# A change to a kernel

A Trainium2 kernel in Tile for eight cores. Each change is traced through the code before it is run; then its result is given, and at the end why.

## The inputs

From the reference program:

~~~python
D_MODEL = 1024
BATCH = 1
SEQ = 512
DEPTH = 1
HEAD_DIM = 64
N_FOX_HEADS = 8
N_SB_HEADS = 8
FOX_WIDTH = N_FOX_HEADS * HEAD_DIM
SB_WIDTH = N_SB_HEADS * HEAD_DIM
IN_COLS = 3 * FOX_WIDTH + N_FOX_HEADS + 3 * SB_WIDTH + 2 * D_MODEL
D_FF = 2816
CONV_WIDTH = 3
Q_BLOCK = 128
LN_EPS = 1e-5
N_MOD = 6
DEEPNORM_ALPHA = (2.0 * DEPTH) ** 0.25
DEEPNORM_BETA = (8.0 * DEPTH) ** -0.25
ATTN_SCALE = HEAD_DIM ** -0.5
kernel_name = "fox_stickbreak_gated_hybrid_deepnorm_adaln"
_drawn_inputs = setup_float32
def setup_float32(seed: int = 0) -> dict:
    key = jax.random.key(0)
    ks = jax.random.split(key, 17)
    f32 = jnp.float32
    d = D_MODEL
    nrm = lambda k, shape, s: jax.random.normal(k, shape, f32) * s
    return {
        "x": nrm(ks[0], (BATCH, SEQ, d), 1.0),
        "c": nrm(ks[1], (BATCH, d), 1.0),
        "w_ada": nrm(ks[2], (d, N_MOD * d), 0.1 * d ** -0.5),
        "b_ada": nrm(ks[3], (N_MOD * d,), 0.01),
        "w_in": nrm(ks[4], (d, IN_COLS), d ** -0.5),
        "b_forget": jnp.linspace(1.0, 5.0, N_FOX_HEADS, dtype=f32) + nrm(ks[5], (N_FOX_HEADS,), 0.1),
        "w_fox_proj": nrm(ks[6], (FOX_WIDTH, d), FOX_WIDTH ** -0.5),
        "w_sb_proj": nrm(ks[7], (SB_WIDTH, d), SB_WIDTH ** -0.5),
        "w_o": nrm(ks[8], (d, d), DEEPNORM_BETA * d ** -0.5),
        "ln1_g": 1.0 + nrm(ks[9], (d,), 0.02),
        "ln1_b": nrm(ks[10], (d,), 0.02),
        "w_up": nrm(ks[11], (d, 2 * D_FF), d ** -0.5),
        "conv_w": nrm(ks[12], (CONV_WIDTH, 2 * D_FF), CONV_WIDTH ** -0.5),
        "conv_b": nrm(ks[13], (2 * D_FF,), 0.01),
        "w_down": nrm(ks[14], (D_FF, d), DEEPNORM_BETA * D_FF ** -0.5),
        "ln2_g": 1.0 + nrm(ks[15], (d,), 0.02),
        "ln2_b": nrm(ks[16], (d,), 0.02),
    }
def setup_float32(seed=0):
    import zlib
    import numpy as np
    out = dict(_drawn_inputs(seed))
    spreads = {}
    factors = {'b_ada': 6.635,
     'ln1_g': 2.728,
     'ln1_b': 2.798,
     'conv_b': 8.0,
     'ln2_g': 2.859,
     'ln2_b': 2.858}
    for name, (base, spread) in spreads.items():
        noise = np.random.default_rng([zlib.crc32(name.encode()), seed]).standard_normal(out[name].shape)
        drawn = base * np.exp(spread * noise) if base else spread * noise
        out[name] = __import__('jax').numpy.asarray(drawn.astype(out[name].dtype))
    for name, factor in factors.items():
        out[name] = (out[name] * factor).astype(out[name].dtype)
    return out
def setup_inputs():
    return {k: jnp.asarray(v).astype(jnp.bfloat16) for k, v in setup_float32(0).items()}
~~~

## The kernel

This version passes the check below.

~~~python
import concourse.bass as bass
import concourse.tile as tile
from concourse import mybir
BF = mybir.dt.bfloat16
F32 = mybir.dt.float32
A = mybir.AluOpType
AF = mybir.ActivationFunctionType
X = mybir.AxisListType.X
G = [list(range(8))]
ALPHA = 2.0 ** 0.25
EPS = 1e-5
BIG = 1e30
KT = [(0, 128), (128, 128), (256, 96)]
def input_shard_spec():
    return {}
def kernel(tc, ins, outs):
    nc = tc.nc
    with (
        tc.sbuf_pool(name="sb", bufs=1) as pool,
        tc.psum_pool(name="ps", bufs=8) as pp,
        tc.tile_pool(name="dr", bufs=1, space=bass.MemoryType.DRAM) as dpool,
        tc.manual_schedule(),
    ):
        body(tc, nc, ins, outs, pool, pp, dpool)
def body(tc, nc, ins, outs, pool, pp, dpool):
    x, w_ada, w_in, w_up = ins["x"], ins["w_ada"], ins["w_in"], ins["w_up"]
    def T(shape, dt, name, tag=None):
        return pool.tile(shape, dt, name=name, tag=tag or name)
    def P(name, dt=F32, shape=(128, 512)):
        return pp.tile(list(shape), dt, tag="ps", name=name)
    def block(outs_, n):
        return tc.collective(replica_groups=G, shared_outs=outs_, sems=n)
    def gather(dst, src, pat):
        with block([dst], 1) as cc:
            inc = cc.remote_dma_broadcast_einops(dst, src, remote_sem=cc.sems[0], repeat=pat)
            cc.wait_inc(cc.sems[0], inc, acquire=[dst])
    pid = nc.partition_id()
    sp, act, pl, ve, te = nc.sync, nc.scalar, nc.gpsimd, nc.vector, nc.tensor
    DEP = mybir.DependencyInfo(mybir.DependencyClass.Sync, mybir.DependencyReason.DATA)
    dmas = []
    def late(out, in_, back=4):
        i = sp.dma_start(out=out, in_=in_)
        if len(dmas) >= back:
            tc.add_manual_dep(i.ins, dmas[-back].ins.name, DEP, reason="load window")
        dmas.append(i)
        return i
    c1 = T([128, 1], BF, "c1")
    act.dma_start(out=c1[:], in_=ins["c"][0, bass.ds(pid * 128, 128)].unsqueeze(1))
    wada = T([128, 2048], BF, "wada")
    sp.dma_start(out=wada[:], in_=w_ada[bass.ds(pid * 128, 128), 0:2048])
    b16 = T([16, 128], BF, "b16")
    act.dma_start(out=b16[:], in_=ins["b_ada"][0:2048].rearrange("(k p) -> k p", p=128))
    xt = T([128, 4, 1024], BF, "xt", "b0")
    for t in range(4):
        (sp if t < 2 else act).dma_start(out=xt[:, t, :], in_=x[0, t * 128:(t + 1) * 128, :])
    nc.scalar.preload_act_table_set("sigmoid_and_others")
    wqk = T([128, 8, 4, 64], BF, "wqk")
    wvf = T([128, 8, 129], BF, "wvf")
    wg = T([128, 8, 256], BF, "wg")
    def wsl(off, n, mul):
        return w_in[:, bass.ds(pid * mul + off, n)].rearrange("(k p) c -> p k c", p=128)
    ident = T([128, 128], BF, "ident")
    pl.memset(ident[:], 0.0)
    pl.affine_select(ident[:], ident[:], [[-1, 128]], A.not_equal, 1.0, 0, 1)
    ones = T([128, 512], BF, "ones")
    ve.memset(ones[:], 1.0)
    epst = T([128, 1], F32, "epst")
    ve.memset(epst[:], EPS)
    id8 = T([16, 16], BF, "id8")
    ve.tensor_scalar(id8[:], ident[0:16, 0:16], 0.125, None, op0=A.mult)
    crow = T([8, 128], BF, "crow")
    pl.dma_start(out=crow[:], in_=ins["c"][0, :].rearrange("(k p) -> k p", p=128))
    cwr = T([8, 352], BF, "cwr")
    for j in range(2):
        pl.dma_start(out=cwr[4 * j:4 * j + 3, :], in_=ins["conv_w"][:, bass.ds(pid * 352 + 2816 * j, 352)])
        pl.dma_start(out=cwr[4 * j + 3:4 * j + 4, :], in_=ins["conv_b"][bass.ds(pid * 352 + 2816 * j, 352)].unsqueeze(0))
    bfor = T([1, 1], BF, "bfor")
    pl.dma_start(out=bfor[:], in_=ins["b_forget"][bass.ds(pid, 1)].unsqueeze(0))
    brow = T([4, 128], BF, "brow")
    pl.dma_start(out=brow[:], in_=ins["b_ada"][bass.ds(pid * 512 + 2048, 512)].rearrange("(k p) -> k p", p=128))
    mfox = T([128, 128], BF, "mfox")
    pl.memset(mfox[:], 0.0)
    pl.affine_select(mfox[:], mfox[:], [[-1, 128]], A.is_ge, BIG, 0, 1)
    msb = T([128, 128], BF, "msb")
    pl.memset(msb[:], 0.0)
    pl.affine_select(msb[:], msb[:], [[-1, 128]], A.is_gt, BIG, 0, 1)
    pair = T([128, 4, 32], F32, "pair")
    npair = T([128, 4, 32], F32, "npair")
    for a in range(4):
        s = slice(32 * a, 32 * a + 32)
        ve.tensor_scalar(pair[s], ident[s, s].unsqueeze(1).to_broadcast([32, 4, 32]), 1.0 / 1024, None, op0=A.mult)
    ve.tensor_scalar(npair[:], pair[:], -1.0, None, op0=A.mult)
    sel2 = T([4, 2, 64], BF, "sel2")
    for jj in range(2):
        for h2 in range(2):
            ve.tensor_copy(sel2[:, jj, 32 * h2:32 * h2 + 32], ident[0:4, 2 * h2 + jj:2 * h2 + jj + 1].to_broadcast([4, 32]))
    tsel = T([128, 2, 32], BF, "tsel")
    t16 = T([128, 16], F32, "t16")
    ve.tensor_reduce(t16[:], ident[:].rearrange("p (r q) -> p q r", q=16), axis=X, op=A.add)
    for j in range(2):
        ve.tensor_copy(tsel[:, j, j::2], t16[:])
        ve.memset(tsel[:, j, 1 - j::2], 0.0)
    TtA = T([128, 387], F32, "TtA")
    TtB = [T([128, 385], F32, "TtB0"), T([128, 513], F32, "TtB1")]
    for tl, col in ((TtA, 128), (TtA, 385), (TtB[0], 384), (TtB[1], 512)):
        ve.memset(tl[:, col:col + 1], 1.0)
    def busy(ps, n):
        for w in range(n):
            te.matmul(ps[:], lhsT=ident[:], rhs=ones[:], start=True, stop=True)
    warm = P("warm")
    busy(warm, 10)
    mps = P("mps")
    te.matmul(mps[:, 0:16], lhsT=b16[:], rhs=id8[:], start=True, stop=False)
    for j in range(16):
        te.matmul(mps[:, j:j + 1], lhsT=wada[:, j * 128:(j + 1) * 128], rhs=c1[:], start=False, stop=(j == 15))
    mcol = T([128, 16], F32, "mcol")
    mc = ve.tensor_copy(mcol[:], mps[:, 0:16])
    md = T([128, 8, 16], F32, "md")
    gather(md[:], mcol[:], "R p f -> S p R f")
    wdma = []
    for n, (dst, src) in enumerate((
            (wqk[:, :, 0, :], wsl(0, 64, 64)), (wqk[:, :, 1, :], wsl(1544, 64, 64)),
            (wqk[:, :, 2, :], wsl(512, 64, 64)), (wqk[:, :, 3, :], wsl(2056, 64, 64)),
            (wvf[:, :, 128:129], wsl(1536, 1, 1)))):
        i = sp.dma_start(out=dst, in_=src)
        wdma.append(i)
    late(wvf[:, :, 0:64], wsl(1024, 64, 64))
    late(wvf[:, :, 64:128], wsl(2568, 64, 64))
    for j in range(2):
        late(wg[:, 4 * j:4 * j + 4, :], wsl(3080, 256, 256)[:, 4 * j:4 * j + 4, :])
    U0 = T([128, 512], BF, "U0")
    pl.memset(U0[:], 1.0)
    pl.affine_select(U0[:], U0[:], [[1, 512]], A.is_ge, 0.0, 0, -1)
    sel = T([4, 128], BF, "sel")
    pl.memset(sel[:], 1.0)
    pl.affine_select(sel[:], sel[:], [[1, 128]], A.is_ge, 0.0, 0, -32)
    pl.affine_select(sel[:], sel[:], [[-1, 128]], A.is_ge, 0.0, 31, 32)
    hb = [T([128, 2, 514], BF, f"hb{t}") for t in range(3)]
    for t in range(3):
        pl.memset(hb[t][:, :, 0:2], 0.0)
    wadr = T([128, 8, 512], BF, "wadr", "b3")
    wadr_src = w_ada[:, bass.ds(pid * 512 + 2048, 512)].rearrange("(k p) c -> p k c", p=128)
    for j in range(4):
        late(wadr[:, 2 * j:2 * j + 2, :], wadr_src[:, 2 * j:2 * j + 2, :])
    wp = T([128, 2, 4, 1024], BF, "wp")
    for j in range(2):
        for b, nm in enumerate(("w_fox_proj", "w_sb_proj")):
            late(wp[64 * j:64 * j + 64, b], ins[nm][256 * j:256 * j + 256, :].rearrange("(q a) c -> q a c", a=4))
    xo = T([128, 2, 256], BF, "xo")
    xos = x[0, :, :].rearrange("(g q) c -> q g c", g=2)[bass.ds(pid * 32, 32)]
    for h in range(4):
        pl.dma_start(out=xo[32 * h:32 * h + 32], in_=xos[:, :, 256 * h:256 * h + 256])
    gR = T([4, 4, 256], BF, "gR")
    for m, nm in enumerate(("ln1_g", "ln1_b", "ln2_g", "ln2_b")):
        pl.dma_start(out=gR[:, m, :], in_=ins[nm][:].rearrange("(h c) -> h c", h=4))
    uT = T([128, 8, 512], BF, "uT", "b2")
    xps = [P("xps", BF, [128, 1024]) for kk in range(4)]
    for t in range(4):
        for k in range(8):
            o = (k % 2) * 512 + t * 128
            i = te.transpose(xps[k // 2][:, o:o + 128], xt[:, t, k * 128:k * 128 + 128], ident[:])
        if t == 2:
            xtr = i
    tc.add_manual_dep(wdma[1].ins, mc.ins.name, DEP, reason="exchange first")
    tc.add_manual_dep(wdma[2].ins, xtr.ins.name, DEP, reason="exchange first")
    cps = P("cps", BF, [128, 1024])
    te.transpose(cps[:, 0:8], crow[:], ident[0:8, 0:8])
    for t, (o, m) in enumerate(KT):
        te.transpose(cps[0:m, 8 + t * 8:16 + t * 8], cwr[:, o:o + m], ident[0:8, 0:8])
    cT = T([128, 8], BF, "cT")
    cwc = T([128, 3, 8], F32, "cwc")
    act.copy(cT[:], cps[:, 0:8])
    act.copy(cwc[:, 0:2, :], cps[:, 8:24].rearrange("p (a b) -> p a b", a=2))
    act.copy(cwc[0:96, 2, :], cps[0:96, 24:32])
    pq, pk = P("pq"), P("pk")
    busy(pq, 4)
    ms = T([128, 16], F32, "ms")
    ve.tensor_reduce(ms[:], md[:].rearrange("p r f -> p f r"), axis=X, op=A.add)
    ve.tensor_scalar(ms[:, 8:16], ms[:, 8:16], 1.0, None, op0=A.add)
    for k in (0, 2, 1, 3, 4, 5, 7, 6):
        src = xps[k // 2][:, (k % 2) * 512:(k % 2) * 512 + 512]
        if k in (2, 3, 7):
            act.activation(uT[:, k, :], src, AF.Identity, bias=ms[:, k:k + 1], scale=ms[:, 8 + k:9 + k])
        else:
            ve.tensor_scalar(uT[:, k, :], src, ms[:, 8 + k:9 + k], ms[:, k:k + 1], op0=A.mult, op1=A.add)
    ks = (0, 2, 1, 3, 4, 5, 7, 6)
    cnt = [0, 0]
    for w in (0, 0, 0, 0, 1, 1, 0, 1, 1, 0, 1, 0, 1, 0, 1, 1):
        n = cnt[w]
        cnt[w] += 1
        k = ks[n]
        te.matmul((pq, pk)[w][:], lhsT=wqk[:, k, 2 * w:2 * w + 2, :].rearrange("p a b -> p (a b)"), rhs=uT[:, k, :], start=(n == 0), stop=(n == 7))
    Q = T([128, 512], BF, "Q")
    K = T([128, 512], BF, "K")
    for a in range(2):
        act.activation(Q[:, 256 * a:256 * a + 256], pq[:, 256 * a:256 * a + 256], AF.Copy, scale=-0.125)
        ve.tensor_copy(K[:, 256 * a:256 * a + 256], pk[:, 256 * a:256 * a + 256])
    az = T([128, 4], F32, "az")
    lf = T([128, 4], F32, "lf")
    lhi = T([128, 4], BF, "lhi")
    llo = T([128, 4], BF, "llo")
    cumB = T([128, 512], F32, "cumB")
    gps = {}
    zA = P("zA")
    zB = [P("zB0"), P("zB1")]
    offA = [(0, 0, 128), (1, 128, 256)]
    def zmm(ps, o, i, half, mask):
        n = 128 * (i + 1)
        hs = slice(64 * half, 64 * half + 64)
        te.matmul(ps[:, o:o + n], lhsT=Q[hs, 128 * i:n], rhs=K[hs, 0:n], start=True, stop=False)
        te.matmul(ps[:, o + 128 * i:o + n], lhsT=ident[:], rhs=mask[:], start=False, stop=True)
    omA = T([128, 384], F32, "omA")
    omB = [T([128, 384], F32, "omB0"), T([128, 512], F32, "omB1")]
    zmm(zA, 0, 0, 1, msb)
    zmm(zA, 128, 1, 1, msb)
    act.activation(omA[:], zA[:, 0:384], AF.Sigmoid)
    zmm(zB[0], 0, 2, 1, msb)
    act.activation(omB[0][:], zB[0][:, 0:384], AF.Sigmoid)
    zmm(zB[1], 0, 3, 1, msb)
    act.activation(omB[1][:], zB[1][:], AF.Sigmoid)
    fps_ = P("fps_")
    te.matmul(fps_[:, 0:4], lhsT=ones[0:1, 0:128], rhs=bfor[:].to_broadcast([1, 4]), start=True, stop=False)
    for n, k in enumerate(ks):
        for t in range(4):
            te.matmul(fps_[:, t:t + 1], lhsT=uT[:, k, t * 128:t * 128 + 128], rhs=wvf[:, k, 128:129], start=False, stop=(n == 7 and t == 3))
    nc.scalar.preload_act_table_set("natural_log_exp_and_others")
    act.activation(az[:], fps_[:, 0:4], AF.Abs)
    act.activation(az[:], az[:], AF.Exp, scale=-1.0)
    act.activation(az[:], az[:], AF.Ln, bias=1.0)
    sA = P("sA")
    zmm(sA, 0, 0, 0, mfox)
    zmm(sA, 128, 1, 0, mfox)
    sB = [P("sB0"), P("sB1")]
    zmm(sB[0], 0, 2, 0, mfox)
    zmm(sB[1], 0, 3, 0, mfox)
    def scan(Tt, o, om, oo, n):
        ve.tensor_tensor_scan(Tt[:, o:o + n][:, ::-1], om[:, oo:oo + n][:, ::-1], ones[:, 0:n], 1.0, op0=A.mult, op1=A.mult)
    scan(TtA, 0, omA, 0, 128)
    scan(TtA, 129, omA, 128, 256)
    aA = T([128, 385], BF, "aA")
    ve.tensor_tensor(aA[:], TtA[:, 1:386], TtA[:, 0:385], op=A.subtract)
    scan(TtB[0], 0, omB[0], 0, 384)
    th = T([128, 2, 512], F32, "th", "wada")
    sg = T([128, 2, 512], BF, "sg")
    vS = T([128, 4, 128], BF, "vS")
    ys = T([128, 512], BF, "ys")
    mn = [T([128, 1], F32, f"mn{i}") for i in range(4)]
    rs = [T([128, 1], F32, f"rs{i}") for i in range(4)]
    LA = T([128, 384], F32, "LA")
    peA = T([128, 384], BF, "peA")
    pnA = T([128, 384], BF, "pnA")
    L = [T([128, 384], F32, "LB0"), T([128, 512], F32, "LB1")]
    pe_ = [T([128, 384], BF, "peB0"), T([128, 512], BF, "peB1")]
    pn = [T([128, 384], BF, "pnB0"), T([128, 512], BF, "pnB1")]
    aB = [T([128, 384], BF, "aB0"), T([128, 512], BF, "aB1")]
    aTA = T([128, 384], BF, "aTA")
    pTA = T([128, 384], BF, "pTA")
    rcol = T([128, 4], BF, "rcol")
    mrow = T([4, 128], BF, "mrow")
    dg = T([128, 3, 2, 3, 128], BF, "dg", "wqk")
    Y = [T([128, 2, 4, 32], BF, f"Y{g}") for g in range(2)]
    gt = T([128, 4, 8, 32], BF, "gt")
    mdr = T([4, 8, 128], BF, "mdr")
    mT = [T([128, 8, 32], BF, f"mT{g}") for g in range(2)]
    aoffs = {(0, 0): 0, (1, 0): 129, (1, 1): 257}
    blocks0 = [(0, 0), (1, 0), (1, 1)]
    vps = {}
    def v_mm(t):
        if t % 2 == 0:
            vps[t // 2] = P("vps")
        ps = vps[t // 2]
        for k in range(8):
            te.matmul(ps[:, t % 2 * 128:t % 2 * 128 + 128], lhsT=uT[:, k, 128 * t:128 * t + 128], rhs=wvf[:, k, 0:128], start=(k == 0), stop=(k == 7))
    def v_ev(h):
        act.copy(vS[:, 2 * h:2 * h + 2, :].rearrange("p a b -> p (a b)"), vps[h][:, 0:256])
    def fox(q):
        src, dst, pe, o, n = ((sA, LA, peA, 0, 128), (sA, LA, peA, 128, 256), (sB[0], L[0], pe_[0], 0, 384), (sB[1], L[1], pe_[1], 0, 512))[q]
        ve.tensor_tensor_reduce(dst[:, o:o + n], src[:, o:o + n], cumB[:, 0:n], 1.0, 3e38, A.add, A.min, mn[q][:])
        return lambda: act.activation(pe[:, o:o + n], dst[:, o:o + n], AF.Exp, bias=mn[q][:], scale=-1.0, accum_out=rs[q][:])
    def norm(q):
        pe, dst, o, n = ((peA, pnA, 0, 128), (peA, pnA, 128, 256), (pe_[0], pn[0], 0, 384), (pe_[1], pn[1], 0, 512))[q]
        ve.reciprocal(rs[q][:], rs[q][:])
        ve.tensor_scalar(dst[:, o:o + n], pe[:, o:o + n], rs[q][:], None, op0=A.mult)
    aT, pT = {}, {}
    def tr_sb(q):
        ta = P("tas", BF, [128, 1024])
        n = 128 * (3 + q)
        for j in range(3 + q):
            te.transpose(ta[:, 128 * j:128 * j + 128], aB[q][:, 128 * j:128 * j + 128], ident[:])
        aT[q] = T([128, 512], BF, f"aTB{q}")
        return lambda: act.copy(aT[q][:, 0:n], ta[:, 0:n])
    def tr_fox(q):
        ta = P("taf", BF, [128, 1024])
        n = 128 * (3 + q)
        for j in range(3 + q):
            te.transpose(ta[:, 128 * j:128 * j + 128], pn[q][:, 128 * j:128 * j + 128], ident[:])
        pT[q] = T([128, 512], BF, f"pTB{q}")
        (act.copy if q == 0 else ve.tensor_copy)(pT[q][:, 0:n], ta[:, 0:n])
    tA = P("tA", BF, [128, 1024])
    for n, b in enumerate(blocks0):
        te.transpose(tA[:, 128 * n:128 * n + 128], aA[:, aoffs[b]:aoffs[b] + 128], ident[:])
    act.copy(aTA[:], tA[:, 0:384])
    ve.tensor_tensor(aB[0][:], TtB[0][:, 1:385], TtB[0][:, 0:384], op=A.subtract)
    ve.scalar_tensor_tensor(lf[:], fps_[:, 0:4], 0.0, az[:], op0=A.min, op1=A.subtract)
    ve.tensor_copy(lhi[:], lf[:])
    ve.tensor_tensor(llo[:], lf[:], lhi[:], op=A.subtract)
    v_mm(0)
    tr_sb(0)()
    cb = P("cb")
    for j in range(4):
        te.matmul(cb[:, 128 * j:512], lhsT=lhi[:, j:j + 1].to_broadcast([128, 128]), rhs=U0[:, 0:512 - 128 * j], start=(j == 0), stop=False)
        te.matmul(cb[:, 128 * j:512], lhsT=llo[:, j:j + 1].to_broadcast([128, 128]), rhs=U0[:, 0:512 - 128 * j], start=False, stop=(j == 3))
    act.copy(cumB[:], cb[:])
    scan(TtB[1], 0, omB[1], 0, 512)
    ve.tensor_tensor(aB[1][:], TtB[1][:, 1:513], TtB[1][:, 0:512], op=A.subtract)
    v_mm(1)
    v_ev(0)
    fox(0)()
    fox(1)()
    e_sb1 = tr_sb(1)
    v_mm(2)
    v_mm(3)
    fox(2)()
    norm(0)
    norm(1)
    e3 = fox(3)
    rps = P("rps")
    te.matmul(rps[:, 0:4], lhsT=brow[:], rhs=ident[0:4, 0:4], start=True, stop=False)
    for j in range(4):
        for k in range(8):
            te.matmul(rps[:, j:j + 1], lhsT=wadr[:, k, 128 * j:128 * j + 128], rhs=cT[:, k:k + 1], start=False, stop=(j == 3 and k == 7))
    tA2 = P("tA2", BF, [128, 1024])
    for n in range(3):
        te.transpose(tA2[:, 128 * n:128 * n + 128], pnA[:, 128 * n:128 * n + 128], ident[:])
    act.copy(pTA[:], tA2[:, 0:384])
    act.copy(rcol[:], rps[:, 0:4])
    yA = P("yA")
    for n, (i, j) in enumerate(blocks0):
        te.matmul(yA[64:128, 128 * i:128 * i + 128], lhsT=vS[:, j, 64:128], rhs=aTA[:, 128 * n:128 * n + 128], start=(j == 0), stop=(j == i))
    for n, (i, j) in enumerate(blocks0):
        te.matmul(yA[0:64, 128 * i:128 * i + 128], lhsT=vS[:, j, 0:64], rhs=pTA[:, 128 * n:128 * n + 128], start=(j == 0), stop=(j == i))
    te.transpose(tA2[0:4, 512:640], rcol[:], ident[:])
    e3()
    act.copy(ys[:, 0:256], yA[:, 0:256])
    act.copy(mrow[:], tA2[0:4, 512:640])
    e_sb1()
    v_ev(1)
    norm(2)
    norm(3)
    with block([Y[0][:], mdr[:], gt[:], Y[1][:]], 4) as cc:
        def send_y(i, g):
            src = ys[:, 256 * g:256 * g + 256].rearrange("p (S t) -> p S t", S=8)
            inc = 0
            for b in range(2):
                inc += cc.remote_dma_broadcast_einops(Y[g][:, b], src[64 * b:64 * b + 64], remote_sem=cc.sems[i], rearrange="R (f a) S t -> S (R f) a t", sizes={"a": 4})
            return lambda: cc.wait_inc(cc.sems[i], inc, acquire=[Y[g][:]])
        def send(i, dst, src, **kw):
            inc = cc.remote_dma_broadcast_einops(dst, src, remote_sem=cc.sems[i], **kw)
            return lambda: cc.wait_inc(cc.sems[i], inc, acquire=[dst])
        wait_y0 = send_y(0, 0)
        wait_md = send(1, mdr[:], mrow[:], repeat="R p f -> S p R f")
        def gate_mm(j, ks):
            if j not in gps:
                gps[j] = P("gps")
            for k in ks:
                te.matmul(gps[j][:], lhsT=wg[:, k, 128 * j:128 * j + 128], rhs=uT[:, k, :], start=(k == 0), stop=(k == 7))
        def gate_act(j):
            act.activation(th[:, j, :], gps[j][:], AF.Tanh, scale=0.5)
            ve.tensor_scalar(sg[:, j, :], th[:, j, :], 1.0, None, op0=A.add)
        def attn_y(q):
            i = 2 + q
            for j in range(i + 1):
                te.matmul(yB[0:64, 128 * q:128 * q + 128], lhsT=vS[:, j, 0:64], rhs=pT[q][:, 128 * j:128 * j + 128], start=(j == 0), stop=(j == i))
            for j in range(i + 1):
                te.matmul(yB[64:128, 128 * q:128 * q + 128], lhsT=vS[:, j, 64:128], rhs=aT[q][:, 128 * j:128 * j + 128], start=(j == 0), stop=(j == i))
        mg = {}
        def merged_mm(g):
            fp, bp = P("fp"), P("bp")
            mg[g] = fp, bp
            for a in range(2):
                for r2 in range(4):
                    pos, c = a * 4 + r2, 2 * r2 + a
                    for b, ps in enumerate((fp, bp)):
                        for r in range(4):
                            te.matmul(ps[:, pos * 32:pos * 32 + 32], lhsT=wp[:, b, r, c * 128:c * 128 + 128], rhs=Y[g][:, b, r, :], start=(r == 0), stop=(r == 3))
        def merged_ve(g):
            fp, bp = mg[g]
            t1 = T([128, 256], F32, f"t1{g}")
            t2 = T([128, 256], F32, f"t2{g}")
            gv = gt[:].rearrange("p (a g) r t -> p g a (r t)", g=2)
            def v3(ap):
                return ap.rearrange("p (a q) -> p a q", a=2)
            ve.tensor_tensor(v3(t1[:]), v3(fp[:, 0:256]), gv[:, g, :, 0:128], op=A.mult)
            ve.tensor_tensor(v3(t2[:]), v3(bp[:, 0:256]), gv[:, g, :, 128:256], op=A.mult)
            ve.tensor_tensor(mT[g][:].rearrange("p c t -> p (c t)"), t1[:], t2[:], op=A.add)
        gate_mm(0, range(4))
        tr_fox(0)
        tr_fox(1)
        gate_mm(0, range(4, 8))
        nc.scalar.preload_act_table_set("silu_and_others")
        gate_act(0)
        gate_mm(1, range(8))
        yB = P("yB")
        attn_y(0)
        attn_y(1)
        gate_act(1)
        act.copy(ys[:, 256:512], yB[:, 0:256])
        wait_gt = send(2, gt[:], sg[:].rearrange("p a (g S t) -> p (a g) S t", g=2, S=8), rearrange="R p b S t -> S p b R t")
        wait_y1 = send_y(3, 1)
        wait_y0()
        wait_md()
        wait_gt()
        wait_y1()
        xa = T([128, 2, 256], F32, "xa")
        gN = T([128, 4, 256], F32, "gN")
        G1h = T([128, 256], F32, "G1h")
        G2p = T([128, 256], F32, "G2p")
        sc2p = T([128, 256], F32, "sc2p")
        sh2 = T([128, 256], F32, "sh2")
        A1 = T([128, 256], F32, "A1")
        B1 = T([128, 256], F32, "B1")
        ag1 = T([128, 256], F32, "ag1")
        ab1 = T([128, 256], F32, "ab1")
        def dgs(ts):
            for t in ts:
                o, m = KT[t]
                for j in range(2):
                    for tap in range(3):
                        ve.tensor_scalar(dg[0:m, t, j, tap, 0:m], ident[0:m, 0:m], cwc[0:m, t, 4 * j + tap:4 * j + tap + 1], None, op0=A.mult)
        nc.scalar.preload_act_table_set("natural_log_exp_and_others")
        merged_mm(0)
        merged_mm(1)
        gmp = [P("gmp0"), P("gmp1")]
        for q in range(2):
            for hf in range(2):
                for jj in range(2):
                    te.matmul(gmp[q][64 * hf:64 * hf + 64, :].rearrange("p (m j c) -> p m j c", m=2, j=2)[:, :, jj, :], lhsT=sel2[:, jj, :],
                              rhs=mdr[:, 4 * q + hf:4 * q + hf + 3:2, :], start=True, stop=True)
        act.activation(xa[:].rearrange("p a b -> p (a b)"), xo[:].rearrange("p a b -> p (a b)"), AF.Copy, scale=ALPHA)
        act.activation(G1h[:], gmp[0][:, 0:256], AF.Copy, scale=0.5, bias=0.5)
        act.activation(sc2p[:], gmp[1][:, 0:256], AF.Copy, bias=1.0)
        act.activation(G2p[:], gmp[1][:, 256:512], AF.Copy, bias=1.0)
        act.copy(sh2[:], gmp[0][:, 256:512])
        dgs((1,))
        merged_ve(0)
        merged_ve(1)
    wo = T([128, 8, 1024], BF, "wo")
    wo_src = ins["w_o"][:, :].rearrange("(k p) c -> p k c", p=128)
    for j in range(8):
        late(wo[:, j:j + 1, :], wo_src[:, j:j + 1, :])
    wup = T([128, 8, 2, 352], BF, "wup")
    wdn = T([128, 3, 1024], BF, "wdn")
    for kh in range(4):
        for j in range(2):
            late(wup[:, 2 * kh:2 * kh + 2, j, :], w_up[256 * kh:256 * kh + 256, bass.ds(pid * 352 + 2816 * j, 352)].rearrange("(k p) c -> p k c", p=128))
    late(wdn[:, 0, :], ins["w_down"][bass.ds(pid * 352, 128), :])
    late(wdn[:, 1, :], ins["w_down"][bass.ds(pid * 352 + 128, 128), :])
    late(wdn[0:96, 2, :], ins["w_down"][bass.ds(pid * 352 + 256, 96), :])
    def wo_mm(g):
        ao = P("ao")
        for pos in range(8):
            c = 2 * (pos % 4) + pos // 4
            for h in range(4):
                te.matmul(ao[32 * h:32 * h + 32, 0:256], lhsT=mT[g][:, pos, :], rhs=wo[:, c, 256 * h:256 * h + 256], start=(pos == 0), stop=(pos == 7))
        return ao
    class Norm:
        def __init__(self, src, gate, res, nm):
            self.src, self.gate, self.res, self.nm = src, gate, res, nm
            self.r = T([128, 256], F32, "r" + nm)
            self.st = T([128, 2], F32, "st" + nm)
            self.s2 = T([128, 3], F32, "s2" + nm)
            self.nv = T([128, 1], F32, "nv" + nm)
        def a(self):
            sq = T([128, 256], BF, "sq" + self.nm)
            r, st = self.r, self.st
            ve.tensor_tensor(r[:], self.src, self.gate, op=A.mult)
            ve.scalar_tensor_tensor(r[:], r[:], 1.0, self.res, op0=A.mult, op1=A.add, accum_out=st[:, 0:1])
            ve.scalar_tensor_tensor(sq[:], r[:], 1.0, r[:], op0=A.mult, op1=A.mult, accum_out=st[:, 1:2])
        def b(self):
            s2, nv = self.s2, self.nv
            lp = P("lnp")
            te.matmul(lp[:, 0:2], lhsT=pair[:].rearrange("p a b -> p (a b)"), rhs=self.st[:], start=True, stop=True)
            te.matmul(lp[:, 2:3], lhsT=npair[:].rearrange("p a b -> p (a b)"), rhs=self.st[:, 0:1], start=True, stop=True)
            ve.tensor_copy(s2[:], lp[:, 0:3])
            ve.scalar_tensor_tensor(nv[:], s2[:, 0:1], s2[:, 2:3], s2[:, 1:2], op0=A.mult, op1=A.add)
            act.activation(nv[:], nv[:], AF.Ln, bias=epst[:])
            act.activation(nv[:], nv[:], AF.Exp, scale=-0.5)
        def affine(self, out, g_, b_, nm):
            tmp = T([128, 256], F32, "tm" + nm)
            ve.scalar_tensor_tensor(tmp[:], self.r[:], self.s2[:, 0:1], g_, op0=A.subtract, op1=A.mult)
            ve.scalar_tensor_tensor(out, tmp[:], self.nv[:], b_, op0=A.mult, op1=A.add)
    U2_ = T([128, 2, 8, 256], BF, "U2", "b3")
    U2 = [U2_[:, g] for g in range(2)]
    xa2 = [T([128, 256], F32, f"xa2{g}") for g in range(2)]
    u2 = [T([128, 256], BF, f"u2{g}") for g in range(2)]
    u2t = [T([128, 256], BF, f"u2t{g}") for g in range(2)]
    actT = T([128, 3, 512], BF, "actT")
    ups = {}
    def u2_tr(g):
        tps = P("u2p", BF, [128, 1024])
        for j in range(2):
            te.transpose(tps[:, 128 * j:128 * j + 128], u2[g][:, 128 * j:128 * j + 128], ident[:])
        ve.tensor_copy(u2t[g][:], tps[:, 0:256])
    def up_mm(g, t):
        o, m = KT[t]
        ps = ups[g, t] = up0 if (g, t) == (0, 0) else P("up")
        for j in range(2):
            for kt in range(8):
                h4, jj = kt // 2, kt % 2
                te.matmul(ps[0:m, 256 * j:256 * j + 256], lhsT=wup[:, kt, j, o:o + m], rhs=U2[g][:, :, jj * 128 + h4 * 32:jj * 128 + h4 * 32 + 32], start=(kt == 0), stop=(kt == 7))
        act.copy(hb[t][0:m, :, 2 + 256 * g:258 + 256 * g], ps[0:m, :].rearrange("p (j n) -> p j n", j=2))
    def conv_ve(g, t):
        o, m = KT[t]
        cv = T([128, 2, 256], F32, f"cv{t}{g}")
        for j in range(2):
            w = cwc[0:m, t, 4 * j:4 * j + 4]
            act.activation(cv[0:m, j, :], ups[g, t][0:m, 256 * j:256 * j + 256], AF.Identity, bias=w[:, 3:4], scale=w[:, 2:3])
            for tap in (1, 0):
                ve.scalar_tensor_tensor(cv[0:m, j, :], hb[t][0:m, j, 256 * g + tap:256 * g + tap + 256], w[:, tap:tap + 1], cv[0:m, j, :], op0=A.mult, op1=A.add)
        sl = T([128, 256], BF, f"sl{t}{g}")
        act.activation(sl[0:m, :], cv[0:m, 0, :], AF.Silu)
        ve.tensor_tensor(actT[0:m, t, 256 * g:256 * g + 256], cv[0:m, 1, :], sl[0:m, :], op=A.mult)
    def conv_pe(g, t):
        o, m = KT[t]
        cv = P("cv")
        for j in range(2):
            for tap in range(3):
                te.matmul(cv[0:m, 256 * j:256 * j + 256], lhsT=dg[0:m, t, j, tap, 0:m], rhs=hb[t][0:m, j, 256 * g + tap:256 * g + tap + 256], start=(tap == 0), stop=(tap == 2))
        sl = T([128, 256], BF, f"slp{t}")
        act.activation(sl[0:m, :], cv[0:m, 0:256], AF.Silu, bias=cwc[0:m, t, 3:4])
        ve.scalar_tensor_tensor(actT[0:m, t, 256 * g:256 * g + 256], cv[0:m, 256:512], cwc[0:m, t, 7:8], sl[0:m, :], op0=A.add, op1=A.mult)
    def lncoef(q):
        lnp = P("lnq")
        te.matmul(lnp[:], lhsT=sel[:], rhs=gR[:, 2 * q:2 * q + 2, :].rearrange("p a b -> p (a b)"), start=True, stop=True)
        act.copy(gN[:, 2 * q:2 * q + 2, :].rearrange("p a b -> p (a b)"), lnp[:])
    ao0 = wo_mm(0)
    lncoef(0)
    act.activation(ag1[:], gN[:, 0, :], AF.Copy, scale=ALPHA)
    act.activation(ab1[:], gN[:, 1, :], AF.Copy, scale=ALPHA)
    ao1 = wo_mm(1)
    lncoef(1)
    n0 = Norm(ao0[:, 0:256], G1h[:], xa[:, 0, :], "10")
    n0.a()
    ve.tensor_tensor(A1[:], gN[:, 0, :], sc2p[:], op=A.mult)
    ve.tensor_tensor(B1[:], gN[:, 1, :], sc2p[:], op=A.mult)
    ve.tensor_tensor(B1[:], B1[:], sh2[:], op=A.add)
    n0.b()
    n0.affine(u2[0][:], A1[:], B1[:], "u")
    with block([U2[0], U2[1]], 2) as cc:
        up0 = P("up")
        busy(up0, 4)
        u2_tr(0)
        busy(up0, 5)
        i0 = cc.remote_dma_broadcast_einops(U2[0], u2t[0][:], remote_sem=cc.sems[0], repeat="R p f -> S p R f")
        n1 = Norm(ao1[:, 0:256], G1h[:], xa[:, 1, :], "11")
        n1.a()
        n1.b()
        n1.affine(u2[1][:], A1[:], B1[:], "u")
        cc.wait_inc(cc.sems[0], i0, acquire=[U2[0]])
        nc.scalar.preload_act_table_set("silu_and_others")
        up_mm(0, 0)
        u2_tr(1)
        i1 = cc.remote_dma_broadcast_einops(U2[1], u2t[1][:], remote_sem=cc.sems[1], repeat="R p f -> S p R f")
        n0.affine(xa2[0][:], ag1[:], ab1[:], "x")
        n1.affine(xa2[1][:], ag1[:], ab1[:], "x")
        cc.wait_inc(cc.sems[1], i1, acquire=[U2[1]])
    conv_ve(0, 0)
    dgs((2,))
    for t in range(1, 3):
        up_mm(0, t)
        conv_ve(0, t)
    for t in range(3):
        up_mm(1, t)
    rcv = T([128, 2, 2, 2, 512], BF, "rcv", "b1")
    part_ = T([128, 2, 2, 2, 512], BF, "part", "b2")
    oall_ = T([128, 2, 8, 256], BF, "oall", "b0")
    oall = [oall_[:, g] for g in range(2)]
    with block([rcv[:], oall_[:]], 6) as cc:
        incs = [0, 0]
        def down(g, h):
            part = part_[:, g, h]
            av = actT[:, :, 256 * g:256 * g + 256].rearrange("p k (m u) -> p k u m", u=2)
            for tt in range(2):
                ps = P("dn")
                for t, (o, m) in enumerate(KT):
                    te.matmul(ps[:], lhsT=av[0:m, t, tt], rhs=wdn[0:m, t, 512 * h:512 * h + 512], start=(t == 0), stop=(t == 2))
                if tt == 0:
                    act.copy(part[:, tt, :], ps[:])
                else:
                    ve.tensor_copy(part[:, tt, :], ps[:])
            incs[g] += cc.remote_dma_broadcast_einops(rcv[:, g, h], part, remote_sem=cc.sems[g], rearrange="R (S q) j c -> S (R q) j c")
        def tail(g):
            fo = P("fo")
            for h in range(2):
                for j in range(2):
                    for hh in range(2):
                        h4 = 2 * h + hh
                        te.matmul(fo[32 * h4:32 * h4 + 32, 0:256], lhsT=tsel[:, j, :], rhs=rcv[:, g, h, j, 256 * hh:256 * hh + 256], start=(j == 0), stop=(j == 1))
            nn = Norm(fo[:, 0:256], G2p[:], xa2[g][:], f"2{g}")
            nn.a()
            nn.b()
            ob = T([128, 256], BF, f"ob{g}")
            nn.affine(ob[:], gN[:, 2, :], gN[:, 3, :], "o")
            ws = []
            for hh in range(2):
                ps = slice(64 * hh, 64 * hh + 64)
                i = cc.remote_dma_broadcast_einops(oall_[ps, g], ob[ps, :], remote_sem=cc.sems[2 + 2 * g + hh], repeat="R p f -> S p R f")
                ws.append((cc.sems[2 + 2 * g + hh], i, oall_[ps, g]))
            return ws
        def store(g, ws):
            for hh, (sem, i, dst) in enumerate(ws):
                cc.wait_inc(sem, i, acquire=[dst])
                for h in (2 * hh, 2 * hh + 1):
                    (act if g == 1 and h % 2 else sp).dma_start(
                        out=outs[0][0, 256 * g:256 * g + 256, 256 * h:256 * h + 256].rearrange("(r t) c -> t r c", t=32),
                        in_=oall[g][32 * h:32 * h + 32])
        down(0, 0)
        conv_ve(1, 0)
        conv_pe(1, 1)
        conv_pe(1, 2)
        down(0, 1)
        nc.scalar.preload_act_table_set("natural_log_exp_and_others")
        down(1, 0)
        down(1, 1)
        cc.wait_inc(cc.sems[0], incs[0], acquire=[rcv[:, 0]])
        w0 = tail(0)
        cc.wait_inc(cc.sems[1], incs[1], acquire=[rcv[:, 1]])
        w1 = tail(1)
        store(0, w0)
        store(1, w1)
~~~

## The check

Each version is built for the chip and then run in the instruction-level simulator with its race detector on. The run must end, and the outputs must be finite and agree with the reference within bounds. A version can fail by a data race, a semaphore race, a deadlock, NaN or inf, wrong values, a read of memory that it has not written, or a refusal by the build. The simulator fills memory that was never written with NaN and refuses most reads of bytes that still belong to an earlier tile. Tile gives a tile its slot at its first write; tiles of one tag take their slots in the order in which the code first writes them, while other ready work may be reordered; a deadlock over slots is found when the kernel is built.

## Change 1, to the kernel above

~~~diff
--- before.py
+++ after.py
@@ -1,3 +1,4 @@
+from contextlib import ExitStack
 import concourse.bass as bass
 import concourse.tile as tile
 from concourse import mybir
@@ -30,10 +31,6 @@
         return pp.tile(list(shape), dt, tag="ps", name=name)
     def block(outs_, n):
         return tc.collective(replica_groups=G, shared_outs=outs_, sems=n)
-    def gather(dst, src, pat):
-        with block([dst], 1) as cc:
-            inc = cc.remote_dma_broadcast_einops(dst, src, remote_sem=cc.sems[0], repeat=pat)
-            cc.wait_inc(cc.sems[0], inc, acquire=[dst])
     pid = nc.partition_id()
     sp, act, pl, ve, te = nc.sync, nc.scalar, nc.gpsimd, nc.vector, nc.tensor
     DEP = mybir.DependencyInfo(mybir.DependencyClass.Sync, mybir.DependencyReason.DATA)
@@ -59,6 +56,9 @@
     wg = T([128, 8, 256], BF, "wg")
     def wsl(off, n, mul):
         return w_in[:, bass.ds(pid * mul + off, n)].rearrange("(k p) c -> p k c", p=128)
+    md = T([128, 8, 16], F32, "md")
+    first = ExitStack()
+    cc = first.enter_context(block([md[:]], 1))
     ident = T([128, 128], BF, "ident")
     pl.memset(ident[:], 0.0)
     pl.affine_select(ident[:], ident[:], [[-1, 128]], A.not_equal, 1.0, 0, 1)
@@ -115,8 +115,8 @@
         te.matmul(mps[:, j:j + 1], lhsT=wada[:, j * 128:(j + 1) * 128], rhs=c1[:], start=False, stop=(j == 15))
     mcol = T([128, 16], F32, "mcol")
     mc = ve.tensor_copy(mcol[:], mps[:, 0:16])
-    md = T([128, 8, 16], F32, "md")
-    gather(md[:], mcol[:], "R p f -> S p R f")
+    cc.wait_inc(cc.sems[0], cc.remote_dma_broadcast_einops(md[:], mcol[:], remote_sem=cc.sems[0], repeat="R p f -> S p R f"), acquire=[md[:]])
+    first.close()
     wdma = []
     for n, (dst, src) in enumerate((
             (wqk[:, :, 0, :], wsl(0, 64, 64)), (wqk[:, :, 1, :], wsl(1544, 64, 64)),
@@ -158,11 +158,8 @@
     for t in range(4):
         for k in range(8):
             o = (k % 2) * 512 + t * 128
-            i = te.transpose(xps[k // 2][:, o:o + 128], xt[:, t, k * 128:k * 128 + 128], ident[:])
-        if t == 2:
-            xtr = i
+            te.transpose(xps[k // 2][:, o:o + 128], xt[:, t, k * 128:k * 128 + 128], ident[:])
     tc.add_manual_dep(wdma[1].ins, mc.ins.name, DEP, reason="exchange first")
-    tc.add_manual_dep(wdma[2].ins, xtr.ins.name, DEP, reason="exchange first")
     cps = P("cps", BF, [128, 1024])
     te.transpose(cps[:, 0:8], crow[:], ident[0:8, 0:8])
     for t, (o, m) in enumerate(KT):
@@ -201,6 +198,17 @@
     llo = T([128, 4], BF, "llo")
     cumB = T([128, 512], F32, "cumB")
     gps = {}
+    vS = T([128, 4, 128], BF, "vS")
+    vps = {}
+    def v_mm(t):
+        if t % 2 == 0:
+            vps[t // 2] = P("vps")
+        ps = vps[t // 2]
+        for k in range(8):
+            te.matmul(ps[:, t % 2 * 128:t % 2 * 128 + 128], lhsT=uT[:, k, 128 * t:128 * t + 128], rhs=wvf[:, k, 0:128], start=(k == 0), stop=(k == 7))
+    def v_ev(h):
+        act.copy(vS[:, 2 * h:2 * h + 2, :].rearrange("p a b -> p (a b)"), vps[h][:, 0:256])
+    v_mm(0)
     zA = P("zA")
     zB = [P("zB0"), P("zB1")]
     offA = [(0, 0, 128), (1, 128, 256)]
@@ -218,6 +226,8 @@
     act.activation(omB[0][:], zB[0][:, 0:384], AF.Sigmoid)
     zmm(zB[1], 0, 3, 1, msb)
     act.activation(omB[1][:], zB[1][:], AF.Sigmoid)
+    v_mm(1)
+    v_ev(0)
     fps_ = P("fps_")
     te.matmul(fps_[:, 0:4], lhsT=ones[0:1, 0:128], rhs=bfor[:].to_broadcast([1, 4]), start=True, stop=False)
     for n, k in enumerate(ks):
@@ -227,12 +237,8 @@
     act.activation(az[:], fps_[:, 0:4], AF.Abs)
     act.activation(az[:], az[:], AF.Exp, scale=-1.0)
     act.activation(az[:], az[:], AF.Ln, bias=1.0)
-    sA = P("sA")
-    zmm(sA, 0, 0, 0, mfox)
-    zmm(sA, 128, 1, 0, mfox)
-    sB = [P("sB0"), P("sB1")]
-    zmm(sB[0], 0, 2, 0, mfox)
-    zmm(sB[1], 0, 3, 0, mfox)
+    v_mm(2)
+    v_mm(3)
     def scan(Tt, o, om, oo, n):
         ve.tensor_tensor_scan(Tt[:, o:o + n][:, ::-1], om[:, oo:oo + n][:, ::-1], ones[:, 0:n], 1.0, op0=A.mult, op1=A.mult)
     scan(TtA, 0, omA, 0, 128)
@@ -242,7 +248,6 @@
     scan(TtB[0], 0, omB[0], 0, 384)
     th = T([128, 2, 512], F32, "th", "wada")
     sg = T([128, 2, 512], BF, "sg")
-    vS = T([128, 4, 128], BF, "vS")
     ys = T([128, 512], BF, "ys")
     mn = [T([128, 1], F32, f"mn{i}") for i in range(4)]
     rs = [T([128, 1], F32, f"rs{i}") for i in range(4)]
@@ -264,15 +269,6 @@
     mT = [T([128, 8, 32], BF, f"mT{g}") for g in range(2)]
     aoffs = {(0, 0): 0, (1, 0): 129, (1, 1): 257}
     blocks0 = [(0, 0), (1, 0), (1, 1)]
-    vps = {}
-    def v_mm(t):
-        if t % 2 == 0:
-            vps[t // 2] = P("vps")
-        ps = vps[t // 2]
-        for k in range(8):
-            te.matmul(ps[:, t % 2 * 128:t % 2 * 128 + 128], lhsT=uT[:, k, 128 * t:128 * t + 128], rhs=wvf[:, k, 0:128], start=(k == 0), stop=(k == 7))
-    def v_ev(h):
-        act.copy(vS[:, 2 * h:2 * h + 2, :].rearrange("p a b -> p (a b)"), vps[h][:, 0:256])
     def fox(q):
         src, dst, pe, o, n = ((sA, LA, peA, 0, 128), (sA, LA, peA, 128, 256), (sB[0], L[0], pe_[0], 0, 384), (sB[1], L[1], pe_[1], 0, 512))[q]
         ve.tensor_tensor_reduce(dst[:, o:o + n], src[:, o:o + n], cumB[:, 0:n], 1.0, 3e38, A.add, A.min, mn[q][:])
@@ -300,53 +296,63 @@
     for n, b in enumerate(blocks0):
         te.transpose(tA[:, 128 * n:128 * n + 128], aA[:, aoffs[b]:aoffs[b] + 128], ident[:])
     act.copy(aTA[:], tA[:, 0:384])
+    v_ev(1)
     ve.tensor_tensor(aB[0][:], TtB[0][:, 1:385], TtB[0][:, 0:384], op=A.subtract)
     ve.scalar_tensor_tensor(lf[:], fps_[:, 0:4], 0.0, az[:], op0=A.min, op1=A.subtract)
     ve.tensor_copy(lhi[:], lf[:])
     ve.tensor_tensor(llo[:], lf[:], lhi[:], op=A.subtract)
-    v_mm(0)
-    tr_sb(0)()
+    scan(TtB[1], 0, omB[1], 0, 512)
+    ve.tensor_tensor(aB[1][:], TtB[1][:, 1:513], TtB[1][:, 0:512], op=A.subtract)
+    sA = P("sA")
+    zmm(sA, 0, 0, 0, mfox)
+    zmm(sA, 128, 1, 0, mfox)
     cb = P("cb")
     for j in range(4):
         te.matmul(cb[:, 128 * j:512], lhsT=lhi[:, j:j + 1].to_broadcast([128, 128]), rhs=U0[:, 0:512 - 128 * j], start=(j == 0), stop=False)
         te.matmul(cb[:, 128 * j:512], lhsT=llo[:, j:j + 1].to_broadcast([128, 128]), rhs=U0[:, 0:512 - 128 * j], start=False, stop=(j == 3))
     act.copy(cumB[:], cb[:])
-    scan(TtB[1], 0, omB[1], 0, 512)
-    ve.tensor_tensor(aB[1][:], TtB[1][:, 1:513], TtB[1][:, 0:512], op=A.subtract)
-    v_mm(1)
-    v_ev(0)
+    sB = [P("sB0"), P("sB1")]
+    zmm(sB[0], 0, 2, 0, mfox)
+    zmm(sB[1], 0, 3, 0, mfox)
     fox(0)()
     fox(1)()
-    e_sb1 = tr_sb(1)
-    v_mm(2)
-    v_mm(3)
+    tr_sb(0)()
     fox(2)()
+    tr_sb(1)()
+    def gate_mm(j, ks):
+        if j not in gps:
+            gps[j] = P("gps")
+        for k in ks:
+            te.matmul(gps[j][:], lhsT=wg[:, k, 128 * j:128 * j + 128], rhs=uT[:, k, :], start=(k == 0), stop=(k == 7))
+    def gate_act(j):
+        act.activation(th[:, j, :], gps[j][:], AF.Tanh, scale=0.5)
+        ve.tensor_scalar(sg[:, j, :], th[:, j, :], 1.0, None, op0=A.add)
+    gate_mm(0, range(8))
     norm(0)
     norm(1)
-    e3 = fox(3)
+    fox(3)()
+    tA2 = P("tA2", BF, [128, 1024])
+    for n in range(3):
+        te.transpose(tA2[:, 128 * n:128 * n + 128], pnA[:, 128 * n:128 * n + 128], ident[:])
+    act.copy(pTA[:], tA2[:, 0:384])
+    nc.scalar.preload_act_table_set("silu_and_others")
+    norm(2)
+    norm(3)
     rps = P("rps")
     te.matmul(rps[:, 0:4], lhsT=brow[:], rhs=ident[0:4, 0:4], start=True, stop=False)
     for j in range(4):
         for k in range(8):
             te.matmul(rps[:, j:j + 1], lhsT=wadr[:, k, 128 * j:128 * j + 128], rhs=cT[:, k:k + 1], start=False, stop=(j == 3 and k == 7))
-    tA2 = P("tA2", BF, [128, 1024])
-    for n in range(3):
-        te.transpose(tA2[:, 128 * n:128 * n + 128], pnA[:, 128 * n:128 * n + 128], ident[:])
-    act.copy(pTA[:], tA2[:, 0:384])
-    act.copy(rcol[:], rps[:, 0:4])
     yA = P("yA")
     for n, (i, j) in enumerate(blocks0):
         te.matmul(yA[64:128, 128 * i:128 * i + 128], lhsT=vS[:, j, 64:128], rhs=aTA[:, 128 * n:128 * n + 128], start=(j == 0), stop=(j == i))
     for n, (i, j) in enumerate(blocks0):
         te.matmul(yA[0:64, 128 * i:128 * i + 128], lhsT=vS[:, j, 0:64], rhs=pTA[:, 128 * n:128 * n + 128], start=(j == 0), stop=(j == i))
+    act.copy(rcol[:], rps[:, 0:4])
     te.transpose(tA2[0:4, 512:640], rcol[:], ident[:])
-    e3()
     act.copy(ys[:, 0:256], yA[:, 0:256])
+    gate_act(0)
     act.copy(mrow[:], tA2[0:4, 512:640])
-    e_sb1()
-    v_ev(1)
-    norm(2)
-    norm(3)
     with block([Y[0][:], mdr[:], gt[:], Y[1][:]], 4) as cc:
         def send_y(i, g):
             src = ys[:, 256 * g:256 * g + 256].rearrange("p (S t) -> p S t", S=8)
@@ -359,14 +365,6 @@
             return lambda: cc.wait_inc(cc.sems[i], inc, acquire=[dst])
         wait_y0 = send_y(0, 0)
         wait_md = send(1, mdr[:], mrow[:], repeat="R p f -> S p R f")
-        def gate_mm(j, ks):
-            if j not in gps:
-                gps[j] = P("gps")
-            for k in ks:
-                te.matmul(gps[j][:], lhsT=wg[:, k, 128 * j:128 * j + 128], rhs=uT[:, k, :], start=(k == 0), stop=(k == 7))
-        def gate_act(j):
-            act.activation(th[:, j, :], gps[j][:], AF.Tanh, scale=0.5)
-            ve.tensor_scalar(sg[:, j, :], th[:, j, :], 1.0, None, op0=A.add)
         def attn_y(q):
             i = 2 + q
             for j in range(i + 1):
@@ -393,12 +391,8 @@
             ve.tensor_tensor(v3(t1[:]), v3(fp[:, 0:256]), gv[:, g, :, 0:128], op=A.mult)
             ve.tensor_tensor(v3(t2[:]), v3(bp[:, 0:256]), gv[:, g, :, 128:256], op=A.mult)
             ve.tensor_tensor(mT[g][:].rearrange("p c t -> p (c t)"), t1[:], t2[:], op=A.add)
-        gate_mm(0, range(4))
         tr_fox(0)
         tr_fox(1)
-        gate_mm(0, range(4, 8))
-        nc.scalar.preload_act_table_set("silu_and_others")
-        gate_act(0)
         gate_mm(1, range(8))
         yB = P("yB")
         attn_y(0)
@@ -538,13 +532,13 @@
     act.activation(ag1[:], gN[:, 0, :], AF.Copy, scale=ALPHA)
     act.activation(ab1[:], gN[:, 1, :], AF.Copy, scale=ALPHA)
     ao1 = wo_mm(1)
-    lncoef(1)
     n0 = Norm(ao0[:, 0:256], G1h[:], xa[:, 0, :], "10")
     n0.a()
     ve.tensor_tensor(A1[:], gN[:, 0, :], sc2p[:], op=A.mult)
     ve.tensor_tensor(B1[:], gN[:, 1, :], sc2p[:], op=A.mult)
     ve.tensor_tensor(B1[:], B1[:], sh2[:], op=A.add)
     n0.b()
+    lncoef(1)
     n0.affine(u2[0][:], A1[:], B1[:], "u")
     with block([U2[0], U2[1]], 2) as cc:
         up0 = P("up")
@@ -575,21 +569,24 @@
     part_ = T([128, 2, 2, 2, 512], BF, "part", "b2")
     oall_ = T([128, 2, 8, 256], BF, "oall", "b0")
     oall = [oall_[:, g] for g in range(2)]
-    with block([rcv[:], oall_[:]], 6) as cc:
+    with block([rcv[:], oall_[:]], 8) as cc:
         incs = [0, 0]
-        def down(g, h):
+        def down(g, h, tt, ev):
             part = part_[:, g, h]
             av = actT[:, :, 256 * g:256 * g + 256].rearrange("p k (m u) -> p k u m", u=2)
-            for tt in range(2):
-                ps = P("dn")
-                for t, (o, m) in enumerate(KT):
-                    te.matmul(ps[:], lhsT=av[0:m, t, tt], rhs=wdn[0:m, t, 512 * h:512 * h + 512], start=(t == 0), stop=(t == 2))
-                if tt == 0:
-                    act.copy(part[:, tt, :], ps[:])
-                else:
-                    ve.tensor_copy(part[:, tt, :], ps[:])
-            incs[g] += cc.remote_dma_broadcast_einops(rcv[:, g, h], part, remote_sem=cc.sems[g], rearrange="R (S q) j c -> S (R q) j c")
-        def tail(g):
+            ps = P("dn")
+            for t, (o, m) in enumerate(KT):
+                te.matmul(ps[:], lhsT=av[0:m, t, tt], rhs=wdn[0:m, t, 512 * h:512 * h + 512], start=(t == 0), stop=(t == 2))
+            if ev == "a":
+                act.copy(part[:, tt, :], ps[:])
+            elif ev == "v":
+                ve.tensor_copy(part[:, tt, :], ps[:])
+            else:
+                act.copy(part[:, tt, 0:256], ps[:, 0:256])
+                ve.tensor_copy(part[:, tt, 256:512], ps[:, 256:512])
+            if tt:
+                incs[g] += cc.remote_dma_broadcast_einops(rcv[:, g, h], part, remote_sem=cc.sems[g], rearrange="R (S q) j c -> S (R q) j c")
+        def total(g):
             fo = P("fo")
             for h in range(2):
                 for j in range(2):
@@ -598,33 +595,41 @@
                         te.matmul(fo[32 * h4:32 * h4 + 32, 0:256], lhsT=tsel[:, j, :], rhs=rcv[:, g, h, j, 256 * hh:256 * hh + 256], start=(j == 0), stop=(j == 1))
             nn = Norm(fo[:, 0:256], G2p[:], xa2[g][:], f"2{g}")
             nn.a()
+            return nn
+        def finish(g, nn):
             nn.b()
             ob = T([128, 256], BF, f"ob{g}")
             nn.affine(ob[:], gN[:, 2, :], gN[:, 3, :], "o")
             ws = []
-            for hh in range(2):
-                ps = slice(64 * hh, 64 * hh + 64)
-                i = cc.remote_dma_broadcast_einops(oall_[ps, g], ob[ps, :], remote_sem=cc.sems[2 + 2 * g + hh], repeat="R p f -> S p R f")
-                ws.append((cc.sems[2 + 2 * g + hh], i, oall_[ps, g]))
+            for h in range(0, 4, 2 - g):
+                ps = slice(32 * h, 32 * (h + 2 - g))
+                sem = cc.sems[4 + h if g else 2 + h // 2]
+                i = cc.remote_dma_broadcast_einops(oall_[ps, g], ob[ps, :], remote_sem=sem, repeat="R p f -> S p R f")
+                ws.append((sem, i, oall_[ps, g], range(h, h + 2 - g)))
             return ws
         def store(g, ws):
-            for hh, (sem, i, dst) in enumerate(ws):
+            for sem, i, dst, hs in ws:
                 cc.wait_inc(sem, i, acquire=[dst])
-                for h in (2 * hh, 2 * hh + 1):
+                for h in hs:
                     (act if g == 1 and h % 2 else sp).dma_start(
                         out=outs[0][0, 256 * g:256 * g + 256, 256 * h:256 * h + 256].rearrange("(r t) c -> t r c", t=32),
                         in_=oall[g][32 * h:32 * h + 32])
-        down(0, 0)
+        down(0, 0, 0, "a")
+        down(0, 0, 1, "a")
         conv_ve(1, 0)
         conv_pe(1, 1)
+        down(0, 1, 0, "a")
         conv_pe(1, 2)
-        down(0, 1)
+        down(0, 1, 1, "a")
         nc.scalar.preload_act_table_set("natural_log_exp_and_others")
-        down(1, 0)
-        down(1, 1)
+        down(1, 0, 0, "a")
+        down(1, 0, 1, "a")
         cc.wait_inc(cc.sems[0], incs[0], acquire=[rcv[:, 0]])
-        w0 = tail(0)
+        t0 = total(0)
+        down(1, 1, 0, "a")
+        down(1, 1, 1, "av")
+        w0 = finish(0, t0)
         cc.wait_inc(cc.sems[1], incs[1], acquire=[rcv[:, 1]])
-        w1 = tail(1)
+        w1 = finish(1, total(1))
         store(0, w0)
         store(1, w1)
~~~

### Trace

1. The diff, hunk by hunk.
 - `ExitStack` is imported; `gather` is removed.
 - `md` and its collective (1 semaphore) move up before `ident`, are entered through `first`, and are closed after the send and wait.
 - The manual dependency of `wdma[2]` on `xtr` goes; `xtr` goes too.
 - `vS`, `vps`, `v_mm`, `v_ev` move up. `v_mm(0)` runs before `zA`, `v_mm(1)` and `v_ev(0)` after the sigmoids, `v_mm(2)`, `v_mm(3)` after the Ln, and `v_ev(1)` after `aTA`. This reorders tag "ps".
 - The `sA`, `sB` score matmuls move down around `cb`; the second scan moves before them.
 - `gate_mm(0)`, `gate_act(0)`, `fox(3)`, both `tr_sb`, and `norm(2)`, `norm(3)` move before the Y block, with the silu preload before `rps`.
 - `lncoef(1)` moves behind `n0.b()`.
 - The last block gets 8 semaphores; `down` works per `tt` with a choice of evacuation; `tail` is split into `total` and `finish`; group 1 is sent in four quarters of 32 partitions.

2. The early collective. `cc = first.enter_context(block([md[:]], 1))` has the same shared output and semaphore count as the removed `gather`. Is `md` used by anything between entry and send? Its own tag is "md", one slot, and the only accesses are the broadcast and `tensor_reduce(ms[:], md[:]...)`, which follows the wait with `acquire=[md[:]]`. Entering earlier advertises the buffer earlier, and no earlier tile owned it. `cc` is rebound only by later `with` statements, after `first.close()`. GpSimd memsets, selects and loads now lie inside the block; they need nothing from a peer. How the entry handshake is emitted is not in the printed lines; every core runs the same order, so no rank's entry follows another rank's send.

3. Dependencies and names. `wdma[1]` still waits for `mc`, whose inputs (`wada`, `b16`, `c1`) are loaded by earlier instructions; no cycle with the SP queue. The dropped `wdma[2]` edge ordered a weight load after transposes of `xt`; it protected no bytes, since `wqk` is first written by these loads. `xtr` has no other reader, and `gather` had one call.

4. PSUM slots, tag "ps", 8 slots, in first-write order: warm, mps, xps0 to xps3, cps, pq fill eight. pk is ninth and can take warm's slot, whose only accesses are ten matmuls. vps0 is tenth and can take that of mps, last read by `mc`. zA, zB0, zB1 are 11 to 13. Does any need a slot whose release lies later in code? The xps reads (uT), the cps copies and the Q/K evacuations all stand before `v_mm(0)`. Only vps0 is still held through the z tiles, and `v_ev(0)` comes before fps_. Closed.

5. The middle of the order: fps_, vps1, tA, sA, cb, sB0, sB1, tas0, tas1, gps0, tA2, rps, yA.
 - At tA: fps_ and vps1 held.
 - At sA: `lf` has read fps_, and `v_ev(1)` has read vps1, both earlier in code.
 - At sB1: sA and sB0 held; cb already has its copy.
 - At tas0: sB0, sB1; `fox(0)` and `fox(1)` precede it.
 - At gps0: sB1 only; at yA: gps0, tA2, rps.
 At most four are held by later instructions, so eight slots suffice. Then taf0, taf1, gps1, yB follow as free slots allow. No slot deadlock here.

6. Engine cycles in that stretch. PE runs `v_mm(2)`, `v_mm(3)`, then the tA transposes, which need `aA` from VectorE, which needs `omA` from ScalarE. ScalarE runs the sigmoids, `v_ev(0)`, Abs, Exp, Ln, the `aTA` copy, `v_ev(1)`, the cumB copy. VectorE runs scans, `aA`, `aB[0]`, `lf`, `lhi`, `llo`, scan, `aB[1]`, then `fox(0)`. `cb` needs `lhi`/`llo`, and `cumB` needs `cb`. `lf` needs `az`, issued on ScalarE before `aTA`. Each arrow goes back to code written earlier; no cycle.

7. Producers for the moved reads.
 - `v_mm(0)` reads `wvf[:, k, 0:128]`; both `late` loads are written earlier, and `uT` is complete.
 - `fox` reads `sA`, `sB`, closures of the body bound before the first call. `fox(3)` reads `cumB[:, 0:512]`, written in full.
 - `tr_sb(1)` reads `aB[1]`, now written before `cb`.
 - `norm(3)` needs `rs[3]`, filled by `fox(3)()`; `norm(2)` likewise.
 - tA2 reads `pnA`, written by `norm(0)` and `norm(1)` above it.
 - yA reads `vS[:, 0:2]`, from `v_ev(0)`; `attn_y` reads slots 2 and 3 from `v_ev(1)`.
 - `gate_act(0)` writes `th`, tag "wada", 4096 bytes a partition like `wada`, whose last reads are the mps matmuls.
 All are written under the names read.

8. PSUM accumulation bits. The Trainium skill's PSUM page says a starting matmul clears the bits of the whole bank over its quadrants, not the data. In vps0, `v_mm(0)` finishes eight matmuls into columns 0:128 before `v_mm(1)` starts columns 128:256; the z matmuls in between are in other banks. The first group is already complete, so clearing its bits costs nothing. In tA2 the later `[0:4, 512:640]` transpose overwrites only its own columns; `pTA` took 0:384. gps0 runs k = 0 to 7 unbroken.

9. Activation sets. All four fox Exps are issued before `preload_act_table_set("silu_and_others")`; after it come copies and Tanh, until the natural-log preload in the Y block. Could `gate_act(1)` meet the wrong set? It comes before that later preload, so no. In the tail, the three Silus of group 1 precede the last natural-log preload, and only copies and Ln/Exp follow.

10. `lncoef(1)` after `n0.b()`: it writes `gN[:, 2:4]`, first read in `finish`. `A1`, `B1`, `ag1`, `ab1` use rows 0 and 1. The PE order becomes pair matmul, npair matmul, lnq; ScalarE gets Ln, Exp, copy. ao0, ao1, lnp, lnq hold four slots at most beside nothing from the merge, whose VectorE reads are earlier.

11. `down`. Calls (0,0,0), (0,0,1) fill both `tt` rows of `part_[:, 0, 0]`, then send at `tt` = 1; the middle pair (0,1,0), (0,1,1) straddles `conv_pe(1, 2)` but touches `actT` columns 0:256 only; the last pair (1,1,0), (1,1,1) follows `total(0)`. `actT` columns 256:512 are written before (1,0,0). `conv_ve` and `conv_pe` still cover t = 0, 1, 2. Each send names the whole `part`, so both rows and both "av" halves precede it. `part_` shares tag "b2" with uT, last read by `gate_mm(1, range(8))`.

12. "av": `act.copy(part[:, tt, 0:256], ps[:, 0:256])` and `ve.tensor_copy(part[:, tt, 256:512], ps[:, 256:512])` read one bank from two engines. Is that a bank conflict? The Trainium skill's PSUM page counts even two reads of one bank and quadrant as a collision, at disjoint columns too. Both accesses are on one Tile PSUM tile, and Tile orders any same-bank pair of two engines within a tensor by bank rather than by bytes. The destinations are disjoint SBUF halves. Closed.

13. Waiting inside the last block. `cc.wait_inc(cc.sems[0], incs[0]...)` now precedes `down(1, 1, ...)`. It needs the group 0 sends of all cores, h = 0 and h = 1, which every core issues before this wait. `incs[0]` has both increments by then, `incs[1]` both before its wait. Group 1's wait needs (1,1,1) on each core, which depends only on group 0 data. No cross-core cycle.

14. `finish` indices. g = 0: step 2, h = 0, 2, partitions 0:64, 64:128, semaphores 2 and 3, ranges {0,1}, {2,3}. g = 1: step 1, h = 0, 1, 2, 3, partitions 32h:32h+32, semaphores 4, 5, 6, 7. With 8 semaphores the highest index fits, and each is waited on once with its own increment. `store` reads exactly 32h:32h+32 after the wait that acquired it; all four column blocks of both groups are stored. `ob[ps, :]` of 32 partitions matches `oall_[ps, 1]` of [32, 8, 256].

15. Split norm. `total(0)` reads `fo` only in `nn.a()`, so the bank frees before the last dn tiles; `finish(0, t0)` uses the object's own `r`, `st`, `s2`, `nv`, named by "20". No shared buffer with "21". The "tmo" temporary is reused across groups, VectorE to VectorE, and was so ordered through its single slot: group 1's write comes after group 0's last read in code.

16. Weighing. No step leaves a failure. The riskiest new accesses are the two-engine evacuation of one bank, closed by the per-bank ordering on `ps`, and the early-opened collective, closed by `acquire=[md[:]]` before `ms`. What remains uncertain is the builder's handling of a collective held open over GpSimd work. The forecast is a pass.

Verdict before the run: it passes the check (chance of passing: 86 in 100).

### Result

The version passed the check.

## Why change 1 passed

A near version failed with a semaphore race:

~~~text
concourse.bass_interp.WorkerRaceCondition: Worker process crashed during simulation: 1 (exit code 1), 3 (exit code 1), 6 (exit code 1), 7 (exit code 1), 8 (exit code 1)
[cut]
~~~

From that version to this one:

~~~diff
--- before.py
+++ after.py
@@ -604,5 +604,5 @@
             for h in range(0, 4, 2 - g):
                 ps = slice(32 * h, 32 * (h + 2 - g))
-                sem = cc.sems[2 + h + g * 2]
+                sem = cc.sems[4 + h if g else 2 + h // 2]
                 i = cc.remote_dma_broadcast_einops(oall_[ps, g], ob[ps, :], remote_sem=sem, repeat="R p f -> S p R f")
                 ws.append((sem, i, oall_[ps, g], range(h, h + 2 - g)))
~~~

The place most easily broken is the numbering of the output semaphores once group 1 is sent in quarters. In `finish`, `range(0, 4, 2 - g)` gives h = 0, 2 for group 0 and h = 0, 1, 2, 3 for group 1. The line `sem = cc.sems[4 + h if g else 2 + h // 2]` gives 2, 3 and then 4, 5, 6, 7. Six broadcasts get six distinct slots, all inside the 8 that the block requests.

The near version had `cc.sems[2 + h + g * 2]`: slots 2, 4 for group 0 and 4, 5, 6, 7 for group 1. Slot 4 served both group 0's second half and group 1's first quarter, and slot 3 stood unused. Each sender adds its own count to every receiver. A fast peer's group 1 increment can therefore help fill the count declared for `oall_[64:128, 0]` while a slow peer's group 0 rows are missing. `cc.wait_inc` holds no engine, and no printed line makes a peer's group 1 send follow this core's group 0 wait or the group 0 increments which that wait counts.

The printed part of the message is a `WorkerRaceCondition` naming no pair. The one line that differs moves a single broadcast, group 0's second half, from slot 4, the only shared slot, to slot 3, and the run then passes. The deciding rule is the detector's: it reports a remote increment that the wait on its slot did not count when it is ordered neither after that wait nor after the increments that the wait counted. The collision comes from the code.

The trace in hindsight. The forecast was right. Step 14 decided it, listing slots 2, 3 and 4 to 7, each "waited on once with its own increment". Step 13 has a false statement: "depends only on group 0 data". `down(1, 1, 1, "av")` reads `actT` columns 256:512, which are group 1 data, and `wdn`; its links to group 0's `rcv` are queue orders, TensorE behind the `fo` matmuls and VectorE behind `nn.a()`. Step 2 rested on a left-out entry handshake: its "so no rank's entry follows another rank's send" does not follow from equal program order, which fixes no order in time between cores. Step 1 is wrong that `fox(3)`, both `tr_sb`, `norm(2)` and `norm(3)` move before the Y block: they already stood before it, and only `gate_mm(0)`, `gate_act(0)` and the silu preload leave the block. The pass settles, for the simulator, the doubt about the early-opened collective and the two-engine evacuation of `ps`; on the chip both are not run. Step 16 named those two as riskiest and omitted the semaphore numbering that the near version broke.

To carry over. When a change splits the remote broadcasts of a collective into unequal numbers of pieces per group, list the semaphore index of every piece over all groups and check that no two separately waited pieces share a slot, unless the later piece's increments are ordered after the earlier piece's wait or after the increments which that wait counts, and that the highest index fits.
